# A change to a kernel

A Trainium2 kernel in raw Bass. Each change is traced through the code before it is run; then its result is given, and at the end why.

## The inputs

From the reference program:

~~~python
D_MODEL = 1024
BATCH = 1
SEQ = 1024
DEPTH = 1
DEC_BATCH = 8
DEC_SEQ = 1
PAST_LEN = 2048
PAGE_SIZE = 128
N_HEADS = 8
KV_HEADS = 2
HEADS_PER_GROUP = N_HEADS // KV_HEADS
HEAD_DIM = 64
Q_DIM = N_HEADS * HEAD_DIM
KV_DIM = KV_HEADS * HEAD_DIM
CMP_LEN = 32
CMP_STRIDE = 16
CMP_HID = 2 * HEAD_DIM
SEL_LEN = 64
N_SEL_BLOCKS = 16
WINDOW = 512
Q_BLOCK = 128
GM_GROUPS = 4
GM_CHUNK = 128
GM_DIM = D_MODEL // 2
GM_GROUP_DIM = GM_DIM // GM_GROUPS
D_FF = -(-8 * D_MODEL // (3 * 256)) * 256
PLE_DIM = 256
N_BUCKETS = 32
MAX_DISTANCE = 128
EPS = 1e-6
NEG_INF = -1e30
FORCE_SCORE = 1e6
IN_DIM = Q_DIM + 6 * KV_DIM + 3 * N_HEADS + 2 * GM_DIM + 2 * D_MODEL
kernel_name = 'nsa_gmlp_parallel_hybrid_step'
~~~

The reference program's inputs, by name, type and shape:

~~~text
x_prompt: float32 [1, 1024, 1024]
x_sample: float32 [8, 1, 1024]
cache_cmp_kv: float32 [1, 160, 128, 2, 2, 64]
cache_slc_kv: float32 [1, 160, 128, 2, 2, 64]
state_win_kv: float32 [1, 8, 512, 2, 2, 64]
page_table: int32 [8, 16]
p_prompt: float32 [1, 1, 1024, 256]
p_sample: float32 [1, 8, 1, 256]
rel_bias: float32 [32, 8]
ln_mix_pre: float32 [1, 1024]
w_in: float32 [1, 1024, 4376]
cmp_pe_k: float32 [1, 32, 64]
cmp_w1_k: float32 [1, 2048, 128]
cmp_w2_k: float32 [1, 128, 64]
cmp_pe_v: float32 [1, 32, 64]
cmp_w1_v: float32 [1, 2048, 128]
cmp_w2_v: float32 [1, 128, 64]
gm_ln_g: float32 [1, 512]
gm_ln_b: float32 [1, 512]
gm_ws: float32 [1, 4, 128, 128]
gm_bs: float32 [1, 4, 128]
w_branch_nsa: float32 [1, 512, 1024]
w_branch_gm: float32 [1, 512, 1024]
w_out: float32 [1, 1024, 1024]
ln_mix_post: float32 [1, 1024]
ln_ffn_pre: float32 [1, 1024]
w_ffn_gate: float32 [1, 1024, 2816]
w_ffn_up: float32 [1, 1024, 2816]
w_ffn_down: float32 [1, 2816, 1024]
ln_ffn_post: float32 [1, 1024]
w_ple: float32 [1, 256, 1024]
w_ple_gate: float32 [1, 1024, 1024]
ln_ple_post: float32 [1, 1024]
~~~

## The kernel

This version passes the check below. Parts that the changes do not touch are left out, as marked.

~~~python
from contextlib import ExitStack
import concourse.bass as bass
from concourse import mybir
F32 = mybir.dt.float32
F32R = mybir.dt.float32r
I32 = mybir.dt.int32
ALU = mybir.AluOpType
ACT = mybir.ActivationFunctionType
AX = mybir.AxisListType.X
P = 128
D = 1024
T = 1024
B = 8
N = T + B
NT = 3
NW = N // NT
DC = D // P
TT = T // P
FFN_PARTS = (6, 6, 5, 5)
FP = max(FFN_PARTS)
# ... lines 21 to 25 left out
NSEL = 33
# ... lines 27 to 35 left out
def tokens(ap):
    return ap.rearrange("p (n w) -> p n w", n=NT)
def chunks(ap, n):
    return ap.rearrange("p (c t) -> p c t", c=n)
class Core:
    pass
class Stage:
    def __init__(self, k, name):
        self.k, self.name, self.stack, self.mine = k, name, ExitStack(), []
# ... lines 45 to 47 left out
    def sems(self, names):
        new = [self.k.nc.alloc_semaphore(f"{self.name}_{n}") for n in names.split()]
        self.mine += new
        return new
# ... lines 52 to 58 left out
def build(nc, g, out, scratch, kept):
    with ExitStack() as ctx:
# ... lines 61 to 65 left out
        sizes = {"X": DC * N, "H": DC * N, "Z": 21360, "W": 2048, "CW": 4096}
        sb("slab", [P, sum(sizes.values()) + 8])
# ... lines 68 to 73 left out
        k.X = place("X", "X", [P, DC, N])
        k.HL = place("HL", "X", [P, DC, N], F32R)
# ... lines 76 to 79 left out
        k.AL = place("AL", "Z", [P, FP, N], F32R, FP * N)
        k.XL = place("XL", "Z", [P, DC, N], F32R)
        k.W = place("W", "W", [P, 2, DC, P])
        k.CW = place("CW", "CW", [P, 4096])
        k.WS = place("WS", "CW", [P, 2, 2, DC, P], F32R)
        k.E = sb("E", [P, 5632])
        k.R1 = sb("R1", [P, N])
        k.ident = sb("ident", [P, P])
        k.ones = sb("ones", [P, P])
        k.gains = sb("gains", [P, 5, DC])
        k.gtok = sb("gtok", [P, TT, 24])
        k.gfm = sb("gfm", [24, B])
        k.pid = sb("pid", [P, B], I32)
        k.relb = sb("relb", [33, H])
        k.tiny = sb("tiny", [P, 16])
        k.kvtok = k.Z[:, 0:9 * KV].rearrange("p (t f) -> p t f", f=KV)
        o = 9 * KV
        k.Q = chunks(k.Z[:, o:o + 4 * N], 4)
        k.KT3 = chunks(k.Z[:, o + 3 * N:o + 6 * N], 3)
        o += 4 * N
        k.KT = chunks(k.Z[:, o:o + 2 * N], 2)
        o += 2 * N
        k.OG = chunks(k.Z[:, o:o + 4 * N], 4)
        o += 4 * N
        k.ON = chunks(k.Z[:, o:o + 4 * N], 4)
        k.ONr = k.Z[:, o:o + 4 * N]
        k.MT = chunks(k.Z[:, 0:8 * N], 8)
# ... lines 107 to 112 stand in the diff
        k.KC = k.E[:, 0:9 * P].rearrange("p (b n) -> p b n", b=9)
        k.VC = k.E[:, 9 * P:18 * P].rearrange("p (b n) -> p b n", b=9)
        k.QS8 = k.Hr[:, 8192:8256].rearrange("p (b h) -> p b h", b=B)
        k.OC = k.E[:, 5176:5240].rearrange("p (b h) -> p b h", b=B)
        k.BB = k.ON[:, 0:2, 0:704]
        k.S = samples(k.ONr[:, 2 * N:2 * N + 704])
        k.unit = k.ONr[:, 704:832]
        k.GT = k.ONr[:, 832:960]
        k.cmp_past = [k.ONr[:, 0:4096], k.Hr[:, 0:4096]]
        k.w1 = k.CW[:].rearrange("p (kv c m) -> p kv c m", kv=2, c=16)
        k.cmp_gathered = [ctx.enter_context(nc.semaphore(f"cmp_gathered_{i}")) for i in range(2)]
        k.w1_in = ctx.enter_context(nc.semaphore("w1_in"))
        k.kv_stored = ctx.enter_context(nc.semaphore("kv_stored"))
        xr = k.X[:].rearrange("p c t -> p (c t)")
        k.past = [x[:, 4096 * i:4096 * (i + 1)] for x in (xr, k.Hr) for i in range(2)]
        k.gathered = [ctx.enter_context(nc.semaphore(f"gathered_{i}")) for i in range(4)]
        k.NB = k.E[:, 2304:4352].rearrange("p (h j) -> p h j", h=H)
        k.BC = k.E[:, 4352:5304].rearrange("p (h m) -> p h m", h=H)
        k.WM = k.E[:, 5304:5432]
        k.used = []
        load_x(k)
        norm_stage(k, "norm1", k.X, spill=True)
        project_kv(k)
        project_quv(k)
        spatial_gate(k)
        compress(k)
        forget_semaphores(k)
        select_blocks(k)
        sample_attention(k)
        bias_tables(k)
        prompt_attention(k)
# ... lines 144 to 155 stand in the diff
    with Stage(k, "load") as st:
        xtok = k.Z[:, 0:9 * D].rearrange("p (t f) -> p t f", f=D)
        ps = st.psum("ps", [P, 4, 1024])
        x_in = st.sems(" ".join(f"x_in_{t}" for t in range(9)))
        eye_in, const_in, ones_set, transposed, copied, rel_in, rel_sub, pid_in, pid_mul = st.sems(
            "eye_in const_in ones_set transposed copied rel_in rel_sub pid_in pid_mul")
        pid1 = st.stack.enter_context(nc.sbuf_tensor("pid1", [P, B + 1], I32))
        far = st.stack.enter_context(nc.sbuf_tensor("far", [32, H], F32))
        block = st.block()
        @block.sync
        def _(sp):
            sp.dma_start(k.ident[:], g["eye"]).then_inc(eye_in, 16)
            for t in range(TT):
                sp.dma_start(xtok[:, t, :], g["x_prompt"][t * P:(t + 1) * P, :]).then_inc(x_in[t], 16)
            sp.dma_start(xtok[0:B, TT, :], g["x_sample"]).then_inc(x_in[TT], 16)
            for i, n in enumerate(("ln_mix_pre", "ln_mix_post", "ln_ffn_pre", "ln_ffn_post", "ln_ple_post")):
                sp.dma_start(k.gains[:, i, :], g[n].rearrange("a (c p) -> p (a c)", p=P),
                             allow_slow_non_contiguous=True).then_inc(const_in, 16)
            sp.wait_ge(const_in, 5 * 16)
        @block.scalar
        def _(act):
            act.dma_start(k.relb[0:32, :], g["rel_bias"]).then_inc(rel_in, 16)
            act.dma_start(far[:], g["rel_bias"][31:32, :].to_broadcast([32, H])).then_inc(rel_in, 16)
            for i in range(16):
                act.dma_start(pid1[8 * i:8 * i + 8, 0:B],
                              g["page_table"][:, i:i + 1].rearrange("b i -> i b").to_broadcast([8, B]),
                              allow_slow_non_contiguous=True).then_inc(pid_in, 16)
            act.dma_start(pid1[:, B:B + 1], g["sixteenth"]).then_inc(pid_in, 16)
        @block.gpsimd
        def _(pool):
# ... lines 186 to 188 left out
            nc.gpsimd.tensor_tensor(k.pid[:], pid1[:, 0:B], pid1[:, B:B + 1].to_broadcast([P, B]),
                                    ALU.add).then_inc(pid_mul, 1)
            pool.wait_ge(pid_mul, 2)
        @block.tensor
        def _(pe):
            pe.wait_ge(eye_in, 16)
            for t in range(9):
                m = P if t < TT else B
                pe.wait_ge(x_in[t], 16)
                if t >= 4:
                    pe.wait_ge(copied, t - 3)
                for c in range(DC):
                    last = nc.tensor.transpose(ps[:, t % 4, c * P:c * P + m], xtok[0:m, t, c * P:(c + 1) * P],
                                               k.ident[0:m, 0:m])
                last.then_inc(transposed, 1)
        @block.vector
        def _(dve):
            nc.vector.memset(k.ones[:], 1.0 / D).then_inc(ones_set, 1)
            nc.vector.memset(k.relb[32:33, :], NEG).then_inc(ones_set, 1)
            for t in range(9):
                m = P if t < TT else B
                dve.wait_ge(transposed, t + 1)
                nc.vector.tensor_copy(k.X[:, :, t * P:t * P + m],
                                      ps[:, t % 4].rearrange("p (c t) -> p c t", c=DC)[:, :, 0:m]).then_inc(copied, 1)
            dve.wait_ge(rel_in, 32)
            nc.vector.tensor_tensor(k.relb[0:32, :], k.relb[0:32, :], far[:], ALU.subtract).then_inc(rel_sub, 1)
            dve.wait_ge(rel_sub, 1)
            dve.wait_ge(ones_set, 2)
            dve.wait_ge(copied, 9)
def forget_semaphores(k):
# ... lines 219 to 232 stand in the diff
        def adds_before(c, pool):
            return sum((x in on_pool) == pool for x in range(c + 1))
        block = st.block()
        @block.sync
        def _(sp):
            if spill:
                sp.dma_start(k.kept, k.X[:].rearrange("p c t -> p (c t)")).then_inc(spilled, 16)
# ... lines 240 to 246 stand in the diff
            act.wait_ge(inverse, 2)
# ... lines 248 to 260 stand in the diff
                else:
                    dve.wait_ge(summed, c)
                    nc.vector.tensor_tensor(ssq, ssq, sq[:, c % 2, :], ALU.add).then_inc(summed, 1)
            dve.wait_ge(mean, 1)
            nc.vector.tensor_scalar(tokens(rstd), ps[:, :, 0:NW], EPS, None, ALU.add).then_inc(inverse, 1)
            dve.wait_ge(inverse, 1)
            nc.vector.reciprocal(rstd, rstd).then_inc(inverse, 1)
            dve.wait_ge(root, 1)
            if residual is None:
                return
            gain = k.gains[:, residual, :]
            def add(c):
                dve.wait_ge(scaled, c + 1)
                nc.vector.tensor_tensor(k.X[:, c, :], onto[:, c, :], ring[:, c % 4, :], ALU.add).then_inc(added, 1)
            for c in range(DC):
                if c >= 4:
                    if c - 4 in on_pool:
                        dve.wait_ge(added_pool, adds_before(c - 4, True))
                    else:
                        dve.wait_ge(added, adds_before(c - 4, False))
                nc.vector.scalar_tensor_tensor(out=ring[:, c % 4, :], in0=src[:, c, :], scalar=gain[:, c:c + 1],
                                               in1=rstd, op0=ALU.mult, op1=ALU.mult).then_inc(scaled, 1)
                if c and c - 1 not in on_pool:
                    add(c - 1)
            add(DC - 1)
            dve.wait_ge(added, DC - len(on_pool))
        @block.gpsimd
        def _(pool):
            if residual is not None:
                for n, c in enumerate(on_pool):
                    pool.wait_ge(scaled, c + 1)
                    nc.gpsimd.tensor_tensor(k.X[:, c, :], onto[:, c, :], ring[:, c % 4, :], ALU.add).then_inc(added_pool, 1)
                pool.wait_ge(added_pool, len(on_pool))
class NormSplit:
    def __init__(self, k, st, gain, rstd):
        self.k, self.gain, self.rstd = k, gain, rstd
        self.scaled, self.hi_done, self.lo_done = st.sems("h_scaled h_hi h_lo")
        self.ring = chunks(k.E[:, 2 * N:5 * N], 3)
    def vector(self, dve):
        k, nc = self.k, self.k.nc
        def scale(c):
            if c >= 3:
                dve.wait_ge(self.lo_done, c - 2)
            nc.vector.scalar_tensor_tensor(out=self.ring[:, c % 3, :], in0=k.X[:, c, :], scalar=k.gains[:, self.gain, c:c + 1],
# ... lines 305 to 319 left out
def gemm_tile(k, acc, s, src, nk):
    for c in range(nk):
        for n in range(NT):
            last = k.nc.tensor.matmul(acc[:, s, n, 0:NW], k.W[:, s, c, :], src[:, c, n * NW:(n + 1) * NW],
                                      start=(c == 0), stop=(c == nk - 1))
    return last
def split_tile(k, acc, s, ws, hi, lo, nk, first=0, more=False, wait=None):
    for c in range(first, nk):
        if wait is not None:
            wait[0].wait_ge(wait[1], c + 1)
        for part, src in ((0, hi), (0, lo), (1, hi)):
            for n in range(NT):
                last = k.nc.tensor.matmul(acc[:, s, n, 0:NW], k.WS[:, ws, part, c, :], src[:, c, n * NW:(n + 1) * NW],
                                          start=(c == 0 and part == 0 and src is hi), stop=(c == nk - 1 and part == 1 and not more))
# ... lines 334 to 340 left out
def project_kv(k):
    nc, g, out, w = k.nc, k.g, k.out, k.g["w_in"]
    with Stage(k, "kv") as st:
        acc = st.psum("acc", [P, 2, NT, 512])
        tp = st.psum("tp", [P, 2, 512])
        mm_done, acc_free, evacuated, tr_done, tp_free, samples_copied, hi_done, split_done, slot_ok = st.sems(
            "mm_done acc_free evacuated tr_done tp_free samples_copied hi_done split_done slot_ok")
        tmp = chunks(k.E[:, 0:2 * N], 2)
# ... lines 349 to 382 left out
        def _(pe):
            pe.sem_inc(mm_done, 2)
            pe.sem_inc(tr_done, 6)
            with pe.Fori(0, 3) as i:
                for s in range(2):
                    pe.wait_ge(split_done, 2 * i + s + 3)
                    pe.wait_ge(acc_free, 2 * i + s + 1)
# ... lines 390 to 394 left out
            pe.wait_ge(acc_free, 7)
# ... lines 396 to 411 left out
        def _(act):
            act.sem_inc(acc_free, 2)
            h.scalar(act)
            with act.Fori(0, 3) as i:
                for s in range(2):
                    act.wait_ge(mm_done, 2 * i + s + 3)
                    act.wait_ge(tr_done, 6 * i + 3 * s + 3)
                    nc.scalar.activation(tokens(tmp[:, s, :]), acc[:, s, :, 0:NW], ACT.Copy).then_inc(evacuated, 1)
                    if s == 0:
                        nc.scalar.activation(tokens(k.KT3[:, i, :]), acc[:, s, :, 0:NW], ACT.Copy).then_inc(acc_free, 1)
                    else:
                        act.wait_ge(evacuated, 2 * i + s + 1)
                        act.sem_inc(acc_free, 1)
            act.wait_ge(mm_done, 9)
            act.wait_ge(tr_done, 6 + 15)
            nc.scalar.activation(tokens(tmp[0:24, 0, :]), acc[0:24, 0, :, 0:NW], ACT.Sigmoid).then_inc(evacuated, 1)
# ... lines 428 to 449 left out
def project_quv(k):
    nc, w = k.nc, k.g["w_in"]
    with Stage(k, "quv") as st:
        acc = st.psum("acc", [P, 2, NT, 512])
        tp = st.psum("tp", [P, 2, 512])
        mm_done, acc_free, tr_done, tp_free, hi_done, split_done, slot_ok = st.sems(
            "mm_done acc_free tr_done tp_free hi_done split_done slot_ok")
        tmp = chunks(k.ONr[:, 0:2 * N], 2)
# ... lines 458 to 476 left out
        def _(pe):
            pe.sem_inc(mm_done, 2)
            pe.sem_inc(tr_done, 6)
            with pe.Fori(0, 2) as i:
                for s in range(2):
                    pe.wait_ge(split_done, 2 * i + s + 3)
                    pe.wait_ge(acc_free, 2 * i + s + 1)
                    split_tile(k, acc, s, s, k.HH, k.HL, DC).then_inc(mm_done, 1)
            with pe.Fori(0, 2) as i:
                for s in range(2):
                    pe.wait_ge(split_done, 2 * i + s + 7)
                    pe.wait_ge(acc_free, 2 * i + s + 5)
                    split_tile(k, acc, s, s, k.HH, k.HL, DC).then_inc(mm_done, 1)
            with pe.Fori(0, 2) as i:
                for s in range(2):
                    pe.wait_ge(split_done, 2 * i + s + 11)
                    pe.wait_ge(acc_free, 2 * i + s + 9)
                    split_tile(k, acc, s, s, k.HH, k.HL, DC).then_inc(mm_done, 1)
                for s in range(2):
                    pe.wait_ge(acc_free, 2 * i + s + 2 + 8 + 1)
# ... lines 497 to 517 left out
        def _(act):
            act.sem_inc(acc_free, 2)
            with act.Fori(0, 2) as i:
                for s in range(2):
                    act.wait_ge(mm_done, 2 * i + s + 3)
                    nc.scalar.activation(tokens(k.Q[:, 2 * i + s, :]), acc[:, s, :, 0:NW], ACT.Copy,
                                         scale=HD ** -0.5).then_inc(acc_free, 1)
            with act.Fori(0, 2) as i:
                for s in range(2):
                    act.wait_ge(mm_done, 2 * i + s + 7)
                    nc.scalar.activation(tokens(k.OG[:, 2 * i + s, :]), acc[:, s, :, 0:NW],
                                         ACT.Gelu_apprx_tanh).then_inc(acc_free, 1)
            with act.Fori(0, 2) as i:
                for s in range(2):
                    act.wait_ge(mm_done, 2 * i + s + 11)
                    act.wait_ge(tr_done, 6 * i + 3 * s + 3)
                    nc.scalar.activation(tokens(tmp[:, s, :]), acc[:, s, :, 0:NW],
                                         ACT.Gelu_apprx_tanh).then_inc(acc_free, 1)
# ... lines 536 to 549 left out
def spatial_gate(k):
    nc, g, out = k.nc, k.g, k.out
    NG = 4
    with Stage(k, "gm") as st:
# ... lines 554 to 556 left out
        const_in, w_turned, w_masked, stats, norm, v_ready, mixed, biased, mixed_free, smp_t, smp, stores = st.sems(
# ... lines 558 to 612 left out
        def _(dve):
# ... lines 614 to 623 left out
            nc.vector.tensor_scalar(rs, mv[:, :, 1], EPS, None, ALU.add).then_inc(norm, 1)
# ... lines 625 to 640 left out
            for a, b, m in ((0, TT, P), (TT, 9, B)):
                v = k.vtok[0:m, a:b, :]
                last = nc.vector.tensor_tensor(v, v, bb[0:m, :].unsqueeze(1).to_broadcast([m, b - a, GM]), ALU.add)
                last.then_inc(stats if a == 0 else v_ready, 1)
            dve.wait_ge(stats, 31)
            for q in range(NG):
                dve.wait_ge(mixed, q + 1)
                nc.vector.tensor_tensor(mix[:, q % 2, :].rearrange("p (c t) -> p c t", c=TT),
                                        ps[:, q % 2].rearrange("p (c t) -> p c t", c=TT),
                                        bs[:, q, :].unsqueeze(1).to_broadcast([P, TT, P]), ALU.add).then_inc(mixed_free, 1)
# ... lines 651 to 653 left out
            for q in range(NG):
                nc.vector.tensor_scalar(vs[:, q, :], sp_[:, q * B:(q + 1) * B], w00[:, q:q + 1], bs[:, q, 0:1],
                                        ALU.mult, ALU.add).then_inc(smp, 1)
# ... lines 657 to 663 left out
def compress(k):
    nc, g = k.nc, k.g
    with Stage(k, "cmp") as st:
# ... lines 667 to 670 left out
        prompt_in, regrouped_k, regrouped_v, w_in, w2_cleared, w2_placed, pe_done, pe_copied, tr_done, tp_copied, pre_done, silu_done, kv_done, kv_copied = st.sems(
            "prompt_in regrouped_k regrouped_v w_in w2_cleared w2_placed pe_done pe_copied tr_done tp_copied pre_done silu_done kv_done kv_copied")
        G = [x.rearrange("p (r f) -> p r f", r=16) for x in k.cmp_past]
        RG = [k.W[:].rearrange("p a c m -> p (a c m)")[:, 0:2048], k.E[:, 3584:5632]]
        TR = k.Hr[:, 4096:8192].rearrange("p (kv c g n) -> p kv c g n", kv=2, c=8, g=2)
        w1 = k.w1
        sh = k.E[:, 2304:2816].rearrange("p (kv g n) -> p kv g n", kv=2, g=2)
        w2k = k.E[:, 2816:3072].rearrange("p (g m) -> p g m", g=2)
        w2v = k.E[:, 3072:3136]
        pos = k.E[:, 3136:3168].rearrange("p (kv c) -> p kv c", kv=2)
# ... lines 681 to 808 left out
def select_blocks(k):
    nc, g = k.nc, k.g
    R = B * H
    with Stage(k, "sel") as st:
        ps = st.psum("ps", [P, 8, 512])
        cleared, q_placed, const_in, scored, negated, exped, inverted, scaled, turned, turned_out, imp1, imp1_out, imp, imp_out, placed, out_c, ranked, row, widened, mask_turned, mask_out, bias_out, tables, cleared_self, oc_out, lg, qf = st.sems(
# ... lines 815 to 832 left out
        SC = room(36, R)[:, 0:NSEL]
        before = room(NSEL * NSEL, R)
# ... lines 835 to 843 left out
        sq = "p (j i) -> p j i"
# ... lines 845 to 890 left out
        def _(dve):
# ... lines 892 to 912 left out
            for i in range(2):
# ... lines 914 to 916 left out
                for x in (16, 21):
                    nc.vector.tensor_tensor(bb[0:B, :, x, :], own[:, 32 * i:32 * i + 32].rearrange("p (b h) -> p b h", h=H),
                                            ps[0:B, 2, 160:168].unsqueeze(1).to_broadcast([B, 4, H]), ALU.add).then_inc(tables, 1)
# ... lines 920 to 938 left out
            one = SC.unsqueeze(1).to_broadcast([R, NSEL, NSEL])
            other = SC.unsqueeze(2).to_broadcast([R, NSEL, NSEL])
            nc.vector.tensor_tensor(C1.rearrange(sq, j=NSEL), one, other, ALU.is_gt).then_inc(ranked, 1)
            nc.vector.tensor_tensor(C2.rearrange(sq, j=NSEL), one, other, ALU.is_equal).then_inc(ranked, 1)
# ... lines 943 to 945 left out
            nc.vector.tensor_tensor(C1, C1, C2, ALU.add).then_inc(ranked, 1)
            dve.wait_ge(ranked, 4)
            nc.vector.tensor_reduce(cnt, C1.rearrange(sq, j=NSEL), AX, ALU.add).then_inc(ranked, 1)
# ... lines 949 to 958 left out
            for i in range(2):
                nc.vector.tensor_tensor(samples(k.BB[:, i, :])[:, :, 0:16, :],
                                        ps[:, 2, 0:128].rearrange("p (r h) -> p r h", h=H).unsqueeze(1).to_broadcast([P, 4, 16, H]),
                                        MASK[:, 32 * i:32 * i + 32].rearrange("p (b h) -> p b h", h=H).unsqueeze(2)
                                        .to_broadcast([P, 4, 16, H]), ALU.add).then_inc(tables, 1)
# ... lines 964 to 972 left out
def sample_attention(k):
    nc, g = k.nc, k.g
    with Stage(k, "smp") as st:
# ... lines 976 to 979 left out
        win_in = st.sems(" ".join(f"win_in_{j}" for j in range(4)))
        tr_done, copied_even, copied_odd, scored, added, maxed, max_turned, max_out, diag, max_spread, centred, exped, summed, sum_spread, inverted, factor, p_ready, pv_done, o_cleared, o_copied, o_turned, o_done, turn_now = st.sems(
            "tr_done copied_even copied_odd scored added maxed max_turned max_out diag max_spread centred exped summed sum_spread "
            "inverted factor p_ready pv_done o_cleared o_copied o_turned o_done turn_now")
        copied = (copied_even, copied_odd)
        G = [x.rearrange("p (r f) -> p r f", r=16) for x in k.past]
        GW = k.CW[:].rearrange("p (j r f) -> p j r f", j=4, r=4)
        kT = k.E[:, 2304:2304 + 2048].rearrange("p (u n) -> p u n", u=4)
# ... lines 988 to 990 left out
        M1, dg, L1, F = (k.ONr[:, o + 64 * i:o + 64 * (i + 1)] for i in range(4))
# ... lines 992 to 1023 left out
        def _(pe):
            with pe.Fori(0, 2) as i:
                for u in range(20):
# ... lines 1027 to 1033 left out
                    for x in range(4):
                        src = G[j][:, 4 * q + x, 0:P] if q < 4 else GW[:, j, x, 0:P]
                        last = nc.tensor.transpose(tp[:, u % 4, x * P:(x + 1) * P], src, k.ident[:])
# ... lines 1037 to 1048 left out
                pe.wait_ge(summed, 2 * i + 2)
# ... lines 1050 to 1074 left out
        def _(dve):
# ... lines 1076 to 1078 left out
            with dve.Fori(0, 2) as i:
                def add(pair):
                    dve.wait_ge(scored, 4 * i + 2 * pair + 2)
                    x = k.S[:, 2 * pair:2 * pair + 2]
                    y = sc[:, pair, 0:352].rearrange("p (b c h) -> p b c h", b=2, h=H)
                    z = k.BB[:, bass.ds(i, 1), pair * 352:(pair + 1) * 352].rearrange("p a (b c h) -> p (a b) c h", b=2, h=H)
                    for c0, c1, m in ((0, 16, P), (17, 21, P), (16, 17, B), (21, 22, B)):
                        nc.vector.tensor_tensor(x[0:m, :, c0:c1, :], y[0:m, :, c0:c1, :], z[0:m, :, c0:c1, :], ALU.add).then_inc(added, 1)
                for u in range(1, 20, 2):
                    dve.wait_ge(tr_done, 20 * i + u + 1)
                    nc.vector.tensor_copy(kT[:, u % 4, :], tp[:, u % 4, :]).then_inc(copied_odd, 1)
                    if u == 13:
                        add(0)
                add(1)
# ... lines 1093 to 1105 left out
                for r, (c0, c1) in enumerate(parts):
                    nc.vector.tensor_reduce(L1.rearrange(by_branch, r=2, b=4)[:, r], pb[:, :, c0:c1, :].rearrange("p b c h -> p b h c"),
                                            AX, ALU.add).then_inc(summed, 1)
                dve.wait_ge(sum_spread, i + 1)
                nc.vector.reciprocal(F, misc[:, 64:128]).then_inc(inverted, 1)
                dve.wait_ge(inverted, i + 1)
                gates = k.GT.rearrange("p (r x) -> p r x", r=2)[:, :, bass.ds(32 * i, 32)]
                nc.vector.tensor_tensor(F.rearrange("p (r x) -> p r x", r=2), F.rearrange("p (r x) -> p r x", r=2), gates,
                                        ALU.mult).then_inc(factor, 1)
                dve.wait_ge(factor, i + 1)
                for r, (c0, c1) in enumerate(parts):
                    f = F[:, 32 * r:32 * r + 32].rearrange("p (b h) -> p b h", b=4).unsqueeze(2).to_broadcast([P, 4, c1 - c0, H])
# ... lines 1118 to 1123 left out
                for gr in range(2):
                    h0 = slice(gr * HD, (gr + 1) * HD)
                    nc.vector.tensor_tensor(k.ON[h0, :, bass.ds(4 * i + T, 4)],
                                            misc[h0, P:2 * P].rearrange("p (b h) -> p h b", b=4)[:, 4 * gr:4 * gr + 4, :],
                                            k.OC[h0, bass.ds(4 * i, 4), 4 * gr:4 * gr + 4].rearrange("p b h -> p h b"),
                                            ALU.add).then_inc(o_done, 1)
            dve.wait_ge(o_done, 4)
def bias_tables(k):
    nc, g = k.nc, k.g
    with Stage(k, "bias") as st:
        ps = st.psum("ps", [P, 4, 512])
        pc = st.psum("pc", [P, 512])
        const_in, repeated, row_done, row_out, shifted, turned_in, cmp_done, cmp_set, cmp_out, gates = st.sems(
# ... lines 1137 to 1182 left out
def prompt_attention(k):
    nc = k.nc
    with Stage(k, "att") as st:
# ... lines 1186 to 1189 left out
        q_ready, scored_s, scored_w, exp_s, exp_w, exp_c, biased, negated, factor, p_ready, pt_done, pt_copied, pv_done, o_copied, turn_cmp = st.sems(
# ... lines 1191 to 1204 left out
        x_back, = st.sems("x_back")
        block = st.block()
        @block.sync
        def _(sp):
            sp.dma_start(k.X[:].rearrange("p c t -> p (c t)"), k.kept).then_inc(x_back, 16)
# ... lines 1210 to 1271 left out
        def _(act):
            def exps(tile, c, gr):
# ... lines 1274 to 1276 left out
                for j, (done, src, dst) in enumerate((
# ... lines 1278 to 1281 left out
                    nc.scalar.activation(dst, src, ACT.Exp, bias=nm[gr][:, j:j + 1],
# ... lines 1283 to 1319 left out
        def _(dve):
# ... lines 1321 to 1326 left out
            def biases_and_maxima(tile, c, gr):
# ... lines 1328 to 1331 left out
                ab = (2 * c + gr) * adds + sum(8 * (3 + (x >= 4)) for x in range(t))
# ... lines 1333 to 1336 left out
                nc.vector.tensor_tensor(x, x, nb, ALU.add).then_inc(biased, 1)
# ... lines 1338 to 1342 left out
                nc.vector.tensor_tensor(x, x, nb, ALU.add).then_inc(biased, 1)
                if len(wb) == 5:
                    nc.vector.tensor_tensor(sW[:, 0:P], sW[:, 0:P], k.WM, ALU.add).then_inc(biased, 1)
                x = sW[:, CMP:CMP + NCP]
                a = 56 - 8 * t
                nc.vector.tensor_tensor(x, x, k.BC[:, hd, a:a + NCP].rearrange("p a m -> p (a m)"), ALU.add).then_inc(biased, 1)
# ... lines 1349 to 1383 left out
def merge(k):
    nc, g, w = k.nc, k.g, k.g["w_in"]
    with Stage(k, "merge") as st:
        acc = st.psum("acc", [P, 2, NT, 512])
        mm = st.sems("gates_done branch_done")
        sig, gated, merged, slot_open, hi_done, split_done, slot_ok = st.sems(
            "sig gated merged slot_open hi_done split_done slot_ok")
        SA = chunks(k.E[:, 0:2 * N], 2)
        TM = chunks(k.E[:, 2 * N:4 * N], 2)
# ... lines 1393 to 1412 left out
        def _(pe):
            pe.sem_inc(mm[0], 1)
            pe.sem_inc(mm[1], 1)
            with pe.Fori(0, 8) as m:
                for j in range(2):
# ... lines 1418 to 1421 left out
                    pe.wait_ge(gated, 2 * m + j + 2)
# ... lines 1423 to 1433 left out
        def _(act):
            act.sem_inc(sig, 2)
            h.scalar(act)
            with act.Fori(0, 8) as m:
                for j in range(2):
                    act.wait_ge(mm[0], 2 * m + j + 2)
                    act.wait_ge(gated, 2 * m + j + 1)
                    nc.scalar.activation(tokens(SA[:, j, :]), acc[:, 0, :, 0:NW], ACT.Sigmoid).then_inc(sig, 1)
        @block.vector
        def _(dve):
            dve.sem_inc(gated, 2)
            dve.sem_inc(merged, 1)
            h.vector(dve)
            with dve.Fori(0, 8) as m:
                dve.wait_ge(merged, m + 1)
                for j in range(2):
                    dve.wait_ge(sig, 2 * m + j + 3)
                    dve.wait_ge(mm[1], 2 * m + j + 2)
                    nc.vector.tensor_tensor(tokens(TM[:, j, :]), tokens(SA[:, j, :]), acc[:, 1, :, 0:NW], ALU.mult).then_inc(gated, 1)
                dve.wait_ge(gated, 2 * m + 4)
                nc.vector.tensor_tensor(k.MT[:, bass.ds(m, 1), :].rearrange("p a t -> p (a t)"), TM[:, 0, :], TM[:, 1, :],
                                        ALU.add).then_inc(merged, 1)
            dve.wait_ge(merged, 9)
def one(ap, m):
    return tokens(ap[:, bass.ds(m, 1), :].rearrange("p a t -> p (a t)"))
def out_projection(k):
    nc, g = k.nc, k.g
    with Stage(k, "out") as st:
# ... lines 1462 to 1467 stand in the diff
        block = st.block()
        @block.sync
        def _(sp):
            with sp.Fori(0, 4) as i:
                for s in range(2):
                    sp.wait_ge(split_done, 2 * i + s + 1)
                    sp.dma_start(k.W[:, s, :, :], weight(g["w_out"], (2 * i + s) * P)).then_inc(k.wfull[s], 16)
            sp.wait_ge(m_lo, DC)
            sp.dma_start(k.Z[:, 0:DC * N], k.kept).then_inc(x_back, 16)
            sp.wait_ge(x_back, 16)
        @block.gpsimd
        def _(pool):
            pool.sem_inc(split_done, 2)
            with pool.Fori(0, 4) as i:
                for s in range(2):
                    pool.wait_ge(k.wfull[s], 16 * i + base[s] + 16)
                    pool.wait_ge(mm_done, 2 * i + s + 1)
                    pool.sem_inc(slot_ok, 1)
                    split_weights(k, pool, s, s, DC, hi_done, 2 * i + s, split_done)
        @block.tensor
        def _(pe):
            pe.sem_inc(mm_done, 2)
            with pe.Fori(0, 4) as i:
                for s in range(2):
                    pe.wait_ge(split_done, 2 * i + s + 3)
                    pe.wait_ge(acc_free, 2 * i + s + 1)
                    split_tile(k, acc, s, s, k.HH, k.HL, DC, wait=(pe, m_lo) if s == 0 else None).then_inc(mm_done, 1)
        @block.scalar
        def _(act):
            act.sem_inc(acc_free, 2)
            for c in range(DC):
                nc.scalar.activation(k.HH[:, c, :], k.MT[:, c, :], ACT.Copy).then_inc(m_hi, 1)
            with act.Fori(0, 4) as i:
# ... lines 1501 to 1512 stand in the diff
        acc = st.psum("acc", [P, 2, NT, 512])
        gate_done, up_done, silu_done, gated, down_done, acc_free, hi_done, split_done, slot_ok, a_hi, a_lo, x_back = st.sems(
            "gate_done up_done silu_done gated down_done acc_free hi_done split_done slot_ok a_hi a_lo x_back")
        done = (gate_done, up_done)
        free = (silu_done, gated)
# ... lines 1518 to 1523 stand in the diff
            m0 = sum(FFN_PARTS[:p])
            parts.append((nf, m0, 2 * m0 + 8 * p, m0 + 4 * p, 8 * p))
        for s in range(2):
            k.wcount[s] += (sum(FFN_PARTS) + 4 * len(FFN_PARTS)) * 16
        block = st.block()
        @block.sync
        def _(sp):
            for nf, m0, t0, s0, d0 in parts:
                with sp.Fori(0, nf) as m:
                    for s in range(2):
                        sp.wait_ge(split_done, 2 * m + (t0 + s + 1))
                        sp.dma_start(k.W[:, s, :, :], weight(g[("w_ffn_gate", "w_ffn_up")[s]], m * P + m0 * P)).then_inc(k.wfull[s], 16)
                with sp.Fori(0, 4) as i:
                    for s in range(2):
                        sp.wait_ge(split_done, 2 * i + (t0 + 2 * nf + s + 1))
                        sp.dma_start(k.W[:, s, 0:nf, :], weight(g["w_ffn_down"][m0 * P:(m0 + nf) * P, :], (2 * i + s) * P)).then_inc(k.wfull[s], 16)
            sp.wait_ge(gate_done, sum(FFN_PARTS) + 1)
            sp.wait_ge(up_done, sum(FFN_PARTS) + 1)
            sp.dma_start(k.X[:].rearrange("p c t -> p (c t)"), k.kept).then_inc(x_back, 16)
            sp.wait_ge(x_back, 16)
        @block.gpsimd
        def _(pool):
            pool.sem_inc(split_done, 2)
            for nf, m0, t0, s0, d0 in parts:
                for s in range(2):
                    pool.wait_ge(k.wfull[s], base[s] + 16 * s0 + 16)
                    pool.wait_ge(down_done, d0 + s + 1)
                    split_weights(k, pool, s, s, DC, hi_done, t0 + s, split_done)
                with pool.Fori(1, nf) as m:
                    for s in range(2):
                        pool.wait_ge(k.wfull[s], 16 * m + (base[s] + 16 * s0 + 16))
                        pool.wait_ge(done[s], m + (m0 + 1))
                        pool.sem_inc(slot_ok, 1)
                        split_weights(k, pool, s, s, DC, hi_done, 2 * m + (t0 + s), split_done)
                for s in range(2):
                    pool.wait_ge(k.wfull[s], base[s] + 16 * (s0 + nf) + 16)
                    pool.wait_ge(done[s], m0 + nf + 1)
                    split_weights(k, pool, s, s, nf, hi_done, t0 + 2 * nf + s, split_done)
                with pool.Fori(1, 4) as i:
                    for s in range(2):
                        pool.wait_ge(k.wfull[s], 16 * i + (base[s] + 16 * (s0 + nf) + 16))
                        pool.wait_ge(down_done, 2 * i + (d0 + s + 1))
                        pool.sem_inc(slot_ok, 1)
                        split_weights(k, pool, s, s, nf, hi_done, 2 * i + (t0 + 2 * nf + s), split_done)
        @block.tensor
        def _(pe):
# ... lines 1570 to 1572 left out
            for nf, m0, t0, s0, d0 in parts:
                for s in range(2):
                    pe.wait_ge(split_done, t0 + s + 3)
                    pe.wait_ge(acc_free, d0 + s + 1)
                    split_tile(k, acc, s, s, k.HH, k.HL, DC, wait=(pe, h.lo_done) if t0 + s == 0 else None).then_inc(done[s], 1)
                with pe.Fori(1, nf) as m:
                    for s in range(2):
                        pe.wait_ge(split_done, 2 * m + (t0 + s + 3))
                        pe.wait_ge(free[s], m + (m0 + 1))
                        split_tile(k, acc, s, s, k.HH, k.HL, DC).then_inc(done[s], 1)
                for s in range(2):
                    pe.wait_ge(split_done, t0 + 2 * nf + s + 3)
                    pe.wait_ge(free[s], m0 + nf + 1)
                    if s == 0:
                        pe.wait_ge(a_lo, m0 + nf)
                        split_tile(k, acc, s, s, k.AH, k.AL, nf - 1, more=True)
                        pe.wait_ge(a_lo, m0 + nf + 1)
                        split_tile(k, acc, s, s, k.AH, k.AL, nf, first=nf - 1).then_inc(down_done, 1)
                    else:
                        split_tile(k, acc, s, s, k.AH, k.AL, nf).then_inc(down_done, 1)
                with pe.Fori(1, 4) as i:
                    for s in range(2):
                        pe.wait_ge(split_done, 2 * i + (t0 + 2 * nf + s + 3))
                        pe.wait_ge(acc_free, 2 * i + (d0 + s + 1))
                        split_tile(k, acc, s, s, k.AH, k.AL, nf).then_inc(down_done, 1)
        @block.scalar
        def _(act):
            act.sem_inc(silu_done, 1)
            act.sem_inc(acc_free, 2)
            h.scalar(act)
            for nf, m0, t0, s0, d0 in parts:
                with act.Fori(0, nf) as m:
                    act.wait_ge(gate_done, m + (m0 + 2))
                    act.wait_ge(gated, m + (m0 + 1))
                    nc.scalar.activation(tokens(SL), acc[:, 0, :, 0:NW], ACT.Silu).then_inc(silu_done, 1)
                    act.wait_ge(gated, m + (m0 + 2))
                    nc.scalar.activation(one(k.AH, m), tokens(GU), ACT.Copy).then_inc(a_hi, 1)
                if d0 == 0:
                    with act.Fori(0, 4) as i:
# ... lines 1612 to 1617 stand in the diff
            dve.sem_inc(a_lo, 1)
            h.vector(dve)
            for nf, m0, t0, s0, d0 in parts:
                with dve.Fori(0, nf) as m:
                    dve.wait_ge(silu_done, m + (m0 + 2))
                    dve.wait_ge(up_done, m + (m0 + 2))
                    dve.wait_ge(a_lo, m + (m0 + 1))
# ... lines 1625 to 1630 stand in the diff
                            dve.wait_ge(down_done, 2 * i + (d0 + s + 3))
# ... lines 1632 to 1638 stand in the diff
        acc = st.psum("acc", [P, 2, NT, 512])
        tp = st.psum("tp", [P, 2, 512])
        p_in, tr_done, tr_copied, gate_done, e_done, sig, gated, hi_done, split_done, slot_ok, x_hi, x_lo = st.sems(
            "p_in tr_done tr_copied gate_done e_done sig gated hi_done split_done slot_ok x_hi x_lo")
# ... lines 1643 to 1648 stand in the diff
        block = st.block()
        @block.sync
        def _(sp):
            sp.dma_start(ptok[:, 0:TT, :], g["p_prompt"].rearrange("(t p) f -> p t f", p=P)).then_inc(p_in, 16)
            sp.dma_start(ptok[0:B, TT, :], g["p_sample"]).then_inc(p_in, 16)
            with sp.Fori(0, 8) as m:
                sp.wait_ge(split_done, m + 1)
                sp.dma_start(k.W[:, 0, 0:8, :], weight(g["w_ple_gate"], m * P)).then_inc(k.wfull[0], 16)
                sp.wait_ge(e_done, m + 1)
                sp.dma_start(k.W[:, 1, 0:2, :], weight(g["w_ple"], m * P)).then_inc(k.wfull[1], 16)
        @block.tensor
        def _(pe):
            pe.sem_inc(gate_done, 1)
            pe.sem_inc(e_done, 1)
            pe.wait_ge(p_in, 32)
            for c in range(2):
                for q in range(3):
                    n = 3 * c + q
                    if n >= 2:
                        pe.wait_ge(tr_copied, n - 1)
                    if q < 2:
                        for t in range(4):
                            last = nc.tensor.transpose(tp[:, n % 2, t * P:(t + 1) * P], ptok[:, 4 * q + t, c * P:(c + 1) * P], k.ident[:])
                    else:
                        last = nc.tensor.transpose(tp[:, n % 2, 0:B], ptok[0:B, TT, c * P:(c + 1) * P], k.ident[0:B, 0:B])
                    last.then_inc(tr_done, 1)
            pe.wait_ge(tr_copied, 6)
            with pe.Fori(0, 8) as m:
                pe.wait_ge(split_done, m + 2)
                pe.wait_ge(sig, m + 1)
                split_tile(k, acc, 0, 0, k.HH, k.XL, DC, wait=(pe, x_lo)).then_inc(gate_done, 1)
                pe.wait_ge(k.wfull[1], 16 * m + base[1] + 16)
                pe.wait_ge(gated, m + 1)
                gemm_tile(k, acc, 1, pT, 2).then_inc(e_done, 1)
        @block.gpsimd
        def _(pool):
            pool.sem_inc(split_done, 1)
            with pool.Fori(0, 8) as m:
                pool.wait_ge(k.wfull[0], 16 * m + base[0] + 16)
                pool.wait_ge(gate_done, m + 1)
                pool.sem_inc(slot_ok, 1)
                split_weights(k, pool, 0, 0, DC, hi_done, m, split_done)
        @block.scalar
        def _(act):
            act.sem_inc(sig, 1)
            for c in range(DC):
                nc.scalar.activation(k.HH[:, c, :], k.X[:, c, :], ACT.Copy).then_inc(x_hi, 1)
            with act.Fori(0, 8) as m:
# ... lines 1697 to 1702 stand in the diff
            for c in range(DC):
                dve.wait_ge(x_hi, c + 1)
                nc.vector.tensor_tensor(k.XL[:, c, :], k.X[:, c, :], k.HH[:, c, :].bitcast(F32), ALU.subtract).then_inc(x_lo, 1)
            for c in range(2):
                for q in range(3):
                    n = 3 * c + q
# ... lines 1709 to 1719 stand in the diff
        ps = st.psum("ps", [P, 4, 1024])
        turned, copied, stores = st.sems("turned copied stores")
        yt = k.Z[:, 0:9 * D].rearrange("p (t f) -> p t f", f=D)
        block = st.block()
        @block.tensor
        def _(pe):
            for t in range(9):
                m = P if t < TT else B
                if t >= 4:
                    pe.wait_ge(copied, t - 3)
                for c in range(DC):
                    last = nc.tensor.transpose(ps[0:m, t % 4, c * P:(c + 1) * P], k.X[:, c, t * P:t * P + m], k.ident[:])
                last.then_inc(turned, 1)
        @block.vector
        def _(dve):
            for t in range(9):
                m = P if t < TT else B
                dve.wait_ge(turned, t + 1)
                nc.vector.tensor_copy(yt[0:m, t, :], ps[0:m, t % 4, :]).then_inc(copied, 1)
        @block.sync
        def _(sp):
            for t in range(9):
                sp.wait_ge(copied, t + 1)
                if t < TT:
                    sp.dma_start(k.out["y_p"][t * P:(t + 1) * P, :], yt[:, t, :]).then_inc(stores, 16)
                else:
                    sp.dma_start(k.out["y_s"], yt[0:B, TT, :]).then_inc(stores, 16)
# ... lines 1747 to 1823 left out
~~~

## The check

Each version is built for the chip and then run in the instruction-level simulator with its race detector on. The run must end, and the outputs must be finite and agree with the reference within bounds. A version can fail by a data race, a semaphore race, a deadlock, NaN or inf, wrong values, a read of memory that it has not written, or a refusal by the build. The simulator fills memory that was never written with NaN and refuses most reads of bytes that still belong to an earlier tile. The race detector takes semaphore waits and drains, with what follows from them, as order. Queue order serves between TensorE's matmuls and transposes, except in the row-tile case below; on another engine it does not order a compute instruction's write after an earlier compute instruction's read, whatever the distance. It also counts as data races, when nothing orders them, two engines on one PSUM bank and 32-partition quadrant, reads included; two matmuls from different row tiles of one tiling mode into one bank and quadrant; and two Pool instructions in which different Q7 cores both read or both write the same 16 partitions, the cores being counted from each operand's start partition. A wait on an engine's compute instruction covers its earlier compute instructions. Most reads of SBUF or PSUM bytes last written under another tensor's name are refused, padding included.

## Change 1, to the kernel above

~~~diff
--- before.py
+++ after.py
@@ -107,6 +107,8 @@
         k.MX = chunks(k.Z[:, 8 * N:16 * N], 8)
         k.MTX = k.MT
         k.F = chunks(k.Z[:, 2 * FP * N:(2 * FP + 8) * N], 8)
+        k.sq = chunks(k.E[:, 2 * N:4 * N], 2)
+        k.ssq = k.E[:, 4 * N:5 * N]
         k.wfull = [ctx.enter_context(nc.semaphore(f"weights_full_{i}")) for i in range(2)]
         k.wcount = [0, 0]
         k.vtok = k.E[:, 0:9 * GM].rearrange("p (t f) -> p t f", f=GM)
@@ -144,12 +146,12 @@
         forget_semaphores(k)
         merge(k)
         out_projection(k)
-        norm_stage(k, "mix_post", k.MX, residual=1, onto=k.MT)
+        norm_stage(k, "mix_post", k.MX, residual=1, onto=k.MT, known=True)
         norm_stage(k, "ffn_pre", k.X, spill=True)
         ffn(k)
-        norm_stage(k, "ffn_post", k.F, residual=3, onto=k.X)
+        norm_stage(k, "ffn_post", k.F, residual=3, onto=k.X, known=True)
         ple(k)
-        norm_stage(k, "ple_post", k.F, residual=4, onto=k.X)
+        norm_stage(k, "ple_post", k.F, residual=4, onto=k.X, known=True)
         store_y(k)
 def load_x(k):
     nc, g = k.nc, k.g
@@ -219,14 +221,29 @@
     k.nc.clear_and_free_semaphores(k.used)
     k.nc.all_engine_barrier()
     k.used = []
-def norm_stage(k, name, src, residual=None, onto=None, spill=False):
+class SquareSum:
+    def __init__(self, k, st):
+        self.k = k
+        self.go, self.squared, self.summed = st.sems("ssq_go ssq_squared ssq_summed")
+    def start(self, dve):
+        self.k.nc.vector.memset(self.k.ssq, 0.0).then_inc(self.summed, 1)
+        dve.sem_inc(self.summed, 1)
+    def square(self, act, chunk, m, s):
+        act.wait_ge(self.summed, m + 1)
+        act.sem_inc(self.go, 1)
+        self.k.nc.scalar.activation(tokens(self.k.sq[:, s, :]), chunk, ACT.Square).then_inc(self.squared, 1)
+    def add(self, dve, m, s):
+        k = self.k
+        dve.wait_ge(self.squared, m + 1)
+        dve.wait_ge(self.summed, m + 2)
+        k.nc.vector.tensor_tensor(k.ssq, k.ssq, k.sq[:, s, :], ALU.add).then_inc(self.summed, 1)
+def norm_stage(k, name, src, residual=None, onto=None, spill=False, known=False):
     nc = k.nc
     with Stage(k, name) as st:
         ps = st.psum("ps", [P, NT, 512])
         squared, summed, mean, inverse, root, scaled, added_pool, added, spilled = st.sems(
             "squared summed mean inverse root scaled added_pool added spilled")
-        sq = chunks(k.E[:, 2 * N:4 * N], 2)
-        ssq = k.E[:, N:2 * N]
+        sq, ssq = k.sq, k.ssq
         rstd = k.R1[:] if name == "norm1" else k.E[:, 0:N]
         ring = chunks(k.E[:, N:5 * N], 4)
         on_pool = (0, 2, 3, 5, 6)
@@ -240,7 +257,7 @@
                 sp.wait_ge(spilled, 16)
         @block.scalar
         def _(act):
-            for c in range(DC):
+            for c in range(0 if known else DC):
                 if c >= 2:
                     act.wait_ge(summed, c - 1)
                 nc.scalar.activation(sq[:, c % 2, :], src[:, c, :], ACT.Square).then_inc(squared, 1)
@@ -248,13 +265,14 @@
             nc.scalar.activation(rstd, rstd, ACT.Sqrt).then_inc(root, 1)
         @block.tensor
         def _(pe):
-            pe.wait_ge(summed, DC)
+            if not known:
+                pe.wait_ge(summed, DC)
             for n in range(NT):
                 last = nc.tensor.matmul(ps[:, n, 0:NW], k.ones[:], ssq[:, n * NW:(n + 1) * NW], start=True, stop=True)
             last.then_inc(mean, 1)
         @block.vector
         def _(dve):
-            for c in range(DC):
+            for c in range(0 if known else DC):
                 dve.wait_ge(squared, c + 1)
                 if c == 0:
                     nc.vector.tensor_copy(ssq, sq[:, 0, :]).then_inc(summed, 1)
@@ -1462,6 +1480,7 @@
         acc = st.psum("acc", [P, 2, NT, 512])
         mm_done, acc_free, hi_done, split_done, slot_ok, m_hi, m_lo, x_back = st.sems(
             "mm_done acc_free hi_done split_done slot_ok m_hi m_lo x_back")
+        squares = SquareSum(k, st)
         base = list(k.wcount)
         for s in range(2):
             k.wcount[s] += 4 * 16
@@ -1501,12 +1520,19 @@
                 for s in range(2):
                     act.wait_ge(mm_done, 2 * i + s + 3)
                     nc.scalar.activation(one(k.MX, 2 * i + s), acc[:, s, :, 0:NW], ACT.Copy).then_inc(acc_free, 1)
+                    act.wait_ge(acc_free, 2 * i + s + 3)
+                    squares.square(act, one(k.MX, 2 * i + s), 2 * i + s, s)
             act.wait_ge(acc_free, 10)
         @block.vector
         def _(dve):
             for c in range(DC):
                 dve.wait_ge(m_hi, c + 1)
                 nc.vector.tensor_tensor(k.HL[:, c, :], k.MT[:, c, :], k.HH[:, c, :].bitcast(F32), ALU.subtract).then_inc(m_lo, 1)
+            squares.start(dve)
+            with dve.Fori(0, 4) as i:
+                for s in range(2):
+                    squares.add(dve, 2 * i + s, s)
+            dve.wait_ge(squares.summed, DC + 2)
 def ffn(k):
     nc, g = k.nc, k.g
     with Stage(k, "ffn") as st:
@@ -1518,6 +1544,7 @@
         SL = k.E[:, 0:N]
         GU = k.E[:, N:2 * N]
         h = NormSplit(k, st, 2, k.E[:, 0:N])
+        squares = SquareSum(k, st)
         base = list(k.wcount)
         parts = []
         for p, nf in enumerate(FFN_PARTS):
@@ -1612,6 +1639,11 @@
                         for s in range(2):
                             act.wait_ge(down_done, 2 * i + s + 3)
                             nc.scalar.activation(one(k.F, 2 * i + s), acc[:, s, :, 0:NW], ACT.Copy).then_inc(acc_free, 1)
+                if nf + m0 == sum(FFN_PARTS):
+                    with act.Fori(0, 4) as i:
+                        for s in range(2):
+                            act.wait_ge(acc_free, 2 * i + (d0 + s + 3))
+                            squares.square(act, one(k.F, 2 * i + s), 2 * i + s, s)
         @block.vector
         def _(dve):
             dve.sem_inc(gated, 1)
@@ -1625,6 +1657,9 @@
                     nc.vector.tensor_tensor(tokens(GU), tokens(SL), acc[:, 1, :, 0:NW], ALU.mult).then_inc(gated, 1)
                     dve.wait_ge(a_hi, m + (m0 + 1))
                     nc.vector.tensor_tensor(one(k.AL, m), tokens(GU), one(k.AH, m).bitcast(F32), ALU.subtract).then_inc(a_lo, 1)
+                last_part = nf + m0 == sum(FFN_PARTS)
+                if last_part:
+                    squares.start(dve)
                 if d0:
                     with dve.Fori(0, 4) as i:
                         for s in range(2):
@@ -1632,7 +1667,10 @@
                             dve.wait_ge(acc_free, 2 * i + (d0 - 8 + s + 3))
                             nc.vector.tensor_tensor(one(k.F, 2 * i + s), one(k.F, 2 * i + s), acc[:, s, :, 0:NW],
                                                     ALU.add).then_inc(acc_free, 1)
+                            if last_part:
+                                squares.add(dve, 2 * i + s, s)
             dve.wait_ge(acc_free, 8 * len(parts) + 2)
+            dve.wait_ge(squares.summed, DC + 2)
 def ple(k):
     nc, g = k.nc, k.g
     with Stage(k, "ple") as st:
@@ -1643,6 +1681,7 @@
         ptok = k.E[:, 2 * N:2 * N + 9 * 256].rearrange("p (t f) -> p t f", f=256)
         pT = chunks(k.Z[:, 8 * N:10 * N], 2)
         SA = k.E[:, 0:N]
+        squares = SquareSum(k, st)
         base = list(k.wcount)
         for s in range(2):
             k.wcount[s] += 8 * 16
@@ -1697,6 +1736,8 @@
                 act.wait_ge(gate_done, m + 2)
                 act.wait_ge(gated, m + 1)
                 nc.scalar.activation(tokens(SA), acc[:, 0, :, 0:NW], ACT.Sigmoid).then_inc(sig, 1)
+                act.wait_ge(gated, m + 2)
+                squares.square(act, one(k.F, m), m, 0)
         @block.vector
         def _(dve):
             dve.sem_inc(gated, 1)
@@ -1709,11 +1750,14 @@
                     dve.wait_ge(tr_done, n + 1)
                     a, w = (q * 512, 512) if q < 2 else (T, B)
                     nc.vector.tensor_copy(pT[:, c, a:a + w], tp[:, n % 2, 0:w]).then_inc(tr_copied, 1)
+            squares.start(dve)
             with dve.Fori(0, 8) as m:
                 dve.wait_ge(sig, m + 2)
                 dve.wait_ge(e_done, m + 2)
                 nc.vector.tensor_tensor(one(k.F, m), tokens(SA), acc[:, 1, :, 0:NW], ALU.mult).then_inc(gated, 1)
+                squares.add(dve, m, 0)
             dve.wait_ge(gated, 9)
+            dve.wait_ge(squares.summed, DC + 2)
 def store_y(k):
     nc = k.nc
     with Stage(k, "store") as st:
~~~

### Trace

1. The diff, hunk by hunk.
- `build`: `k.sq` = E[2N:4N] = 2064..4128 and `k.ssq` = E[4N:5N] = 4128..5160. E has 5632 columns.
- Calls: `known=True` for mix_post, ffn_post and ple_post.
- `SquareSum`: semaphores go, squared and summed, with methods start, square and add.
- `norm_stage`: `ssq` moves from E[N:2N] to E[4N:5N]; the known form skips the squares, the adds and PE's wait.
- out, ffn, ple: one `SquareSum` each, squares on ACT, adds on DVE, and a final wait for summed at DC + 2.

2. Counts in `SquareSum`. The memset gives 1 and `dve.sem_inc(self.summed, 1)` gives 1. Add m waits `m + 2` and adds 1, so after add m the value is m+3. Add 0 waits 2, add 4 waits 6, add 7 waits 9 and leaves 10. The final `DC + 2` is 10 and is met exactly. Each add waits for the previous one, so the read of ssq after its write is ordered by semaphore. The Trainium skill's VectorE page says that the drain alone does not make this read safe, and the wait supplies what is needed.

3. Slot reuse with two slots (out, ffn). Square m writes slot m%2, last read by add m-2, whose completion leaves m+1. Square waits `m + 1`. For m=2 it needs 3, which is add 0; for m=7 it needs 8, which is add 5. The slot is free each time.

4. Slot reuse in ple, where s is always 0. Square m must follow add m-1, which leaves m+2, while square only waits m+1. Is the slot overwritten early? ACT first runs `act.wait_ge(gated, m + 2)`. gated starts at 1 and product m brings it to m+2. Product m is issued on DVE after add m-1, and a wait on an engine's compute instruction covers its earlier compute instructions. For m=1, gated ≥ 3 is product 1, behind add 0. For m=7, gated ≥ 9 is product 7, behind add 6. That line closes the gap.

5. The threshold 1 at square 0. It can be reached by the memset or by the following `sem_inc`, both on DVE.
- In ffn, square 0 first waits acc_free ≥ 24+3 = 27, raised by DVE's F add, behind `start`. Both increments have then been issued and the memset is finished.
- In ple, gated ≥ 2 likewise comes after `start`.
- In out, ACT waits acc_free ≥ 3, raised by ACT itself, so nothing there orders it behind `start`. A sequencer increment can overtake the memset: the Trainium skill's PSUM page shows a nop's increment firing while the engine's instruction is still in flight. Either increment may therefore meet `>= 1`.
What depends on it? Square 0 touches MX and E[2064:3096], never ssq, and slot 0 has no earlier reader in the stage's printed lines. Add 0 needs both increments. No data depends on which came first. Both increments come from one engine's stream in program order, not from two sources. Whether the detector counts this as a semaphore race is the open point; the printed lines do not settle it.

6. out_projection, values. ACT's acc_free is 2, plus 1 per evacuation, so evacuation m gives m+3. `act.wait_ge(acc_free, 2 * i + s + 3)` therefore orders the read of MX chunk m after its write. Chunk and slot are both [128, 3, 344]. At m=7 the wait is 10. For the last square, DVE waits squared 8 and then summed 10, so the stage does not close before it. The extra ACT work delays acc_free only through summed. DVE's adds wait on PE only through ACT's squares, and each evacuation needs squares and adds of earlier chunks only, so there is no cycle. `kept` is reloaded into Z[0:8N], and MX is Z[8N:16N], which is disjoint.

7. ffn. FFN_PARTS sums to 22; the last part has nf=5, m0=17, d0=24, so it alone meets `nf + m0 == 22`. F add m raises acc_free to 24+m+3, the value ACT awaits: 27 at m=0, 34 at m=7. DVE then waits squared m+1. ACT has issued its last `a_hi` copy by then and needs only acc_free and summed, so the pair advances in turn.

8. ffn memory. `NormSplit.ring` is E[2N:5N], exactly sq and ssq. Is the memset a write after open reads? The ring's readers ran in the first part. In the last part DVE waits `a_hi`, which covers ACT's earlier reads, and `a_lo`, which covers DVE's own earlier ones. PE consumes HH and HL, not the ring. ACT's first square follows a DVE increment, so DVE's ring reads are behind it. SL and GU are E[0:2N], disjoint.

9. ple memory. `ptok` is E[2064:4368]; it overlaps sq and the first 240 columns of ssq. PE reads ptok in six transposes. DVE's copy n waits `tr_done, n + 1`, so tr_done ≥ 6 precedes the memset. Square 0 follows gated ≥ 2, which is also after that. F chunk m is written by DVE under gated m+2, the value ACT awaits. PE's next sigmoid input waits on sig and gated only, so nothing circles back.

10. norm_stage. ssq is now ring slot 3 and sq is slots 1 and 2. DVE writes the ring only after `root`, which follows `inverse` and `mean`, so PE's read of ssq is complete. The earlier placement used slot 0 under the same waits. In the unknown form PE still waits summed DC. In the known form PE's read relies on the stage's end: DVE ended on summed 10. The code of Stage's exit is left out; the source reads made with no wait by the printed norm stages need the same ordering. PSUM: the last acc readers are awaited (acc_free 10, 8·4+2 = 34, gated 9) before ps is written.

11. Remaining. Square and the fp32 adds are legal from SBUF to SBUF. All views are of E under one name. `go` is raised and never awaited, so no wait can be confused by it. Three more semaphores in each of three stages is a small growth.

12. Weighing. Data order, counts and progress close in all three stages. The riskiest access is the reused single slot in ple, closed by `act.wait_ge(gated, m + 2)`. The one unclosed point is the threshold 1 in out_projection, harmless to the data and fed by one engine; if anything fails first, it is a semaphore race there. The forecast leans to a pass.

Verdict before the run: it passes the check (chance of passing: 60 in 100).

### Result

The version failed with a semaphore race.

~~~text
SemaphoreRace: Activation (I-8465) waits for semaphore $132 out_ssq_summed >= 1, which can be met by DVE (I-8506) (incremented it to 1) and also by DVE (I-8507) (incremented it to 2): on hardware the wait may pass after either.
~~~

## Trying a fix

Step 5 found it: in `out`, ACT's wait I-8465 for `out_ssq_summed` >= 1 can be met by I-8506 (memset) or I-8507 (`sem_inc`), since nothing orders the second after the first. The repair must supply that order inside `start`, shared by all three stages.

~~~diff
--- before.py
+++ after.py
@@ -228,4 +228,5 @@
     def start(self, dve):
         self.k.nc.vector.memset(self.k.ssq, 0.0).then_inc(self.summed, 1)
+        dve.wait_ge(self.summed, 1)
         dve.sem_inc(self.summed, 1)
     def square(self, act, chunk, m, s):
~~~

The second increment now follows a wait that counts the memset's increment, so for ACT's threshold 1 it is ordered after the increment counted. Totals stay the same: 2 after `start`, 10 after add 7. The new wait depends only on DVE's own memset, so it adds no cycle. Later increments already wait for `m + 2`. The remaining risk is a fault in ffn or ple that the first message hid; their memory and counts recount cleanly. Chance of passing: 86 in 100.

The patched version passed the check.

The pass confirms that a wait between the memset's increment and the `sem_inc` removes the race; the patched version was not run on a chip. The patch removes the race that the check reports and keeps the whole change. "The repair must supply that order inside `start`" is too strong: dropping the second increment and recounting the thresholds would also remove the ambiguity. The printed lines show no second place to mend.

## Why change 1 failed

For a wait for at least a count, an increment that it did not count is safe when it is ordered after the wait, or after the increments that the wait counted. The check's text names a semaphore race without defining it; this rule is settled from the tools' source. One engine's stream does not by itself give that order between a memset's completion and a sequencer's `sem_inc`.

Before the change these lines had no such wait: `norm_stage` raised its own `summed` once per DVE instruction, with no `sem_inc` beside them.

On a chip the old order looks harmless: square 0 reads MX and writes E[2064:3096], never `ssq`, and add 0 still needs both. Only the checker objects, by the printed lines; no chip run was made.

The trace in hindsight. Step 5 found the place and then let it go. It wrote "Either increment may therefore meet `>= 1`", quoted the right stage and the right wait, and showed correctly that no data depends on the order. It then said that both increments come from one engine's stream "not from two sources", and left open whether the detector counts this.

The open point was fair, since the check's text does not define the race. What misled was the weight given to the common engine: the rule asks for order between the increments, and the step's own remark that a `sem_inc` can overtake the memset denies that order. The pass of the patched version, which adds this order and changes nothing else, bears this out.

Step 12 rightly named a semaphore race there as the first thing that could fail, but it gave weight to the lack of harm to the data and to the single engine, and leaned to a pass. The ordering in ffn (`acc_free` 27) and ple (`gated` 2) in step 5 recounts correctly: there ACT already waits behind a later DVE instruction.

Three smaller statements of the trace are inexact, and none bears on the failure. Step 6 says that the extra ACT work delays `acc_free` only through `summed`; each square itself also stands before the next evacuation in ACT's program. Step 9 speaks of six transposes of `ptok`; the loops issue six groups, 18 transposes in all, and only the last of each group raises `tr_done`, so its bound of 6 stands. Step 9 also says that PE waits on `sig` and `gated` only; PE waits on `split_done`, `x_lo` and `k.wfull[1]` as well, and none of these waits on the squares or the adds of the same chunk.

To carry over. The same holds for any two increments of one semaphore that nothing orders, when a wait can be met by either.
